# A change to a kernel

A Trainium2 kernel in raw Bass. Each change is traced through the code before it is run; then its result is given, and at the end why.

## The inputs

From the reference program:

~~~python
D_MODEL = 2048
BATCH = 1
SEQ = 256
DEPTH = 1
MIX_WIDTH = D_MODEL
ATTN_WIDTH = MIX_WIDTH // 2
SSM_WIDTH = MIX_WIDTH - ATTN_WIDTH
ATTN_HEAD_DIM = 128
ATTN_HEADS = ATTN_WIDTH // ATTN_HEAD_DIM
MOBA_BLOCK = 256
MOBA_TOPK = 3
Q_CHUNK = 32
SSM_HEAD_DIM = 64
SSM_HEADS = SSM_WIDTH // SSM_HEAD_DIM
SSM_GROUPS = 2
SSM_HEADS_PER_GROUP = SSM_HEADS // SSM_GROUPS
SSM_STATE = 128
SSM_CONV = 4
SSD_CHUNK = 128
XBC_WIDTH = SSM_WIDTH + 2 * SSM_GROUPS * SSM_STATE
IN_COLS = 3 * ATTN_WIDTH + SSM_WIDTH + XBC_WIDTH + SSM_HEADS
SPLIT_POINTS = (ATTN_WIDTH, 2 * ATTN_WIDTH, 3 * ATTN_WIDTH,
                3 * ATTN_WIDTH + SSM_WIDTH, 3 * ATTN_WIDTH + SSM_WIDTH + XBC_WIDTH)
D_FF = 5632
FFN_CONV = 3
EPS = 1e-6
ATTN_WIDTH_2 = D_MODEL // 2
HEAD_DIM_ATTN = 128
N_HEADS_ATTN = ATTN_WIDTH_2 // HEAD_DIM_ATTN
DILATION_PATTERNS = ((128, 1), (512, 4), (2048, 16))
RET_WIDTH = D_MODEL // 2
N_HEADS_RET = 4
RET_V_DIM = RET_WIDTH // N_HEADS_RET
RET_CHUNK = 128
def setup_inputs(seed=0):
    out = dict(first_inputs(seed))
    for name, value in second_inputs(seed + 1).items():
        if name != "x":
            out[name + "_2"] = value
    return out
def setup_inputs(seed=0):
    import zlib
    import numpy as np
    out = dict(_drawn_inputs(seed))
    spreads = {}
    factors = {'norm1_w': 2.876,
     'q_norm_w': 8.0,
     'k_norm_w': 8.0,
     'ssm_conv_b': 3.1,
     'ssm_norm_w': 4.646,
     'norm2_w': 4.511,
     'ffn_conv_b': 4.483,
     'norm_gain_2': 8.0,
     'b_ada_2': 4.977,
     'ret_decay_logit_f_2': 21.984,
     'final_gain_2': 23.03,
     'ret_decay_logit_b_2': 26.032}
    for name, (base, spread) in spreads.items():
        noise = np.random.default_rng([zlib.crc32(name.encode()), seed]).standard_normal(out[name].shape)
        drawn = base * np.exp(spread * noise) if base else spread * noise
        out[name] = __import__('jax').numpy.asarray(drawn.astype(out[name].dtype))
    for name, factor in factors.items():
        out[name] = (out[name] * factor).astype(out[name].dtype)
    return out
~~~

## The kernel

This version passes the check below. Parts that the changes do not touch are left out, as marked.

~~~python
from contextlib import ExitStack
import concourse.bass as bass
from concourse import mybir
F32 = mybir.dt.float32
F32R = mybir.dt.float32r
ALU = mybir.AluOpType
ACT = mybir.ActivationFunctionType
AX_X = mybir.AxisListType.X
P = 128
S = 256
D = 2048
DT = D // P
EPS = 1e-6
SCALE = float(P) ** -0.5
HEADS = 8
SSM_HEADS = 16
FF_TILES = 44
FF_GROUPS = FF_TILES // 4
# ... lines 19 to 21 left out
LEAD = 4
B_IN, B_OUT, B_FF = 0, 11, 15
B_IN2 = B_FF + 3 * FF_GROUPS
B_OUT2 = B_IN2 + 14
BLOCKS = B_OUT2 + 4
G_IN, G_OUT, G_FF = 0, 11, 15
# ... lines 28 to 34 stand in the diff
NAT, NAT2 = (9, 10), (6, 7, 10, 13)
CONVERTED = (80, 81, 82, 83, 87, 91)
OUT_TILES = [8, 9, 10, 11, 12, 13, 14, 15, 0, 1, 2, 3, 4, 5, 6, 7]
OUT_UNITS = ([(0, k) for k in range(5)] + [(1, k) for k in range(5)] + [(0, 5), (1, 5)] + [(0, 6), (0, 7), (1, 6), (1, 7)]
# ... lines 39 to 44 left out
COLS = dict(norm1=16, norm2=16, ssm_norm=8, q_norm=1, k_norm=1, gain2=16, final=16, b_ada=48,
            d_skip=8, ssm_conv=12 * 5, ffn_conv=88 * 4, dt_bias=1, a_log=1, decay=8, eps=1)
# ... lines 47 to 53 left out
ADA_FIRST = ADA_TILES - ADA_STEP * (FF_GROUPS - 1)
def build(nc, xT, weights, w_dt, w_ada, c_rows, params, const1, const2, rows, outT):
    ctx = ExitStack()
    with ctx:
        at = [(nc.sbuf_base + 127) // 128 * 128]
        def place(name, shape, dtype=F32, offset=None):
# ... lines 60 to 62 left out
            if offset is None:
# ... lines 64 to 69 left out
        X, _ = place("X", [P, DT, S])
# ... lines 71 to 79 left out
        cst, _ = place("cst", [P, 3 * P + 32])
        rb, _ = place("rb", [P, S])
        small, _ = place("small", [P, 512])
        modT, _ = place("modT", [P, 48])
        ones, ident, tri, ident32 = cst[:, 0:P], cst[:, P:2 * P], cst[:, 2 * P:3 * P], cst[:, 3 * P:]
# ... lines 85 to 98 left out
        HRT, _ = place("HRT", [P, 2, S], offset=o1)
        assert e <= area
        ACUM, _ = place("ACUM", [SSM_HEADS, 3, P], offset=area + 1024 * Q0)
# ... lines 102 to 117 left out
        SQX2, o = place("SQX2", [P, 2, 4, S], offset=o)
        ah2, o = place("ah2", [P, 4, S], F32R, offset=o)
        al2, o = place("al2", [P, 4, S], F32R, offset=o)
        TH, _ = place("TH", [P, 8, S], offset=area)
# ... lines 122 to 130 left out
        SQX4, _ = place("SQX4", [P, 2, 4, S], offset=ada_at)
        PS = ctx.enter_context(nc.psum_tensor("PS", [P, 8, 512], F32))
        def col(name, i=0, n=1):
            return prm[:, AT[name] + i:AT[name] + i + n]
        own = PS[:, 4:8, 0:S]
        rcol = small[:, 228:232].rearrange("p (k c) -> p k c", k=2)
# ... lines 137 to 160 left out
        s_warm = sem("s_warm")
# ... lines 162 to 165 left out
        s_sq, s_sum, s_ss, s_root, s_rb = (sem("s_sq"), sem("s_sum"), sem("s_ss"), sem("s_root"), sem("s_rb"))
        s_dve, s_act = sem("s_dve"), sem("s_act")
# ... lines 168 to 194 left out
        s_fold, s_own, s_near, s_far = sem("s_fold"), sem("s_own"), sem("s_near"), sem("s_far")
        s_rcol, s_icol, s_spread, s_gain = sem("s_rcol"), sem("s_icol"), sem("s_spread"), sem("s_gain")
# ... lines 197 to 199 left out
        def _(sp):
# ... lines 201 to 210 left out
            for n, (first, tiles) in enumerate(FINAL):
                sp.wait_ge(s_fin, n + 1)
                sp.dma_start(outT[:, first:first + tiles, :], X[:, first:first + tiles, :]).then_inc(s_out, 16)
# ... lines 214 to 219 left out
        def _(pool):
# ... lines 221 to 228 left out
            pool.wait_ge(s_qk, HEADS)
# ... lines 230 to 241 left out
        def _(act):
            links = [0]
            def link(ins):
                links[0] += 1
                ins.then_inc(s_act, 1)
                act.wait_ge(s_act, links[0])
            def split(blk, j):
                blk, j = blk + j // RAW, j % RAW
                act.wait_ge(s_raw[j], blk * 16 + 16)
                act.wait_ge(s_used, blk * RAW + j + 1)
                act.activation(whi[:, j % SPLIT, :], raw[:, j, :], ACT.Copy).then_inc(s_hi, 1)
# ... lines 253 to 255 left out
            def squares(k, c, buf):
                if k == 3 and c == 2:
                    act.activation(small[:, 241:242], col("eps"), ACT.Sqrt).then_inc(s_warm, 1)
                if k == 2 and c == 3:
                    act.wait_ge(s_al, FF_GROUPS)
# ... lines 261 to 270 left out
            def gained(t, squared):
                act.wait_ge(s_sq, squared)
                act.activation(X[:, t, :], X[:, t, :], ACT.Copy, scale=col("final", t)).then_inc(s_gain, 1)
            def root(k, n):
                act.wait_ge(s_ss, k + 1)
                act.activation(rb[:, :], PS[:, 4, 0:S], ACT.Sqrt, bias=col("eps"), scale=1.0 / n).then_inc(s_root, 1)
            def column_root(k):
                act.wait_ge(s_ss, k + 1)
                act.activation(rcol[:, k - 2, :], PS[:, 2 * late_par[k - 2], 0:2], ACT.Sqrt, bias=col("eps"),
                               scale=1.0 / D).then_inc(s_rcol, 1)
            def scaled_hi(name, first, end):
                for t in range(first, end):
                    act.activation(gh[:, t, :], X[:, t, :], ACT.Copy, scale=col(name, t)).then_inc(s_gh, 1)
            act.dma_start(prm[:, :], params).then_inc(s_prm, 16)
            act.dma_start(cst[:, :], const1[:, 0:3 * P + 32]).then_inc(s_cst, 16)
            act.wait_ge(s_prm, 16)
            act.activation(small[:, 240:241], col("eps"), ACT.Copy).then_inc(s_warm, 1)
            for u in range(DT // 2):
# ... lines 289 to 291 left out
                for t in (2 * u, 2 * u + 1):
                    act.activation(gh[:, t, :], X[:, t, :], ACT.Copy, scale=col("norm1", t)).then_inc(s_gh, 1)
# ... lines 294 to 299 left out
            def ssm_base(g, t):
# ... lines 301 to 304 left out
                act.activation(conv_acc[:, t, :], U[:, 4 * g + t, 3:3 + S], ACT.Identity,
                               bias=col("ssm_conv", w), scale=col("ssm_conv", w + 4)).then_inc(s_base, 1)
# ... lines 307 to 312 left out
            def head_squares(b, k):
# ... lines 314 to 318 left out
                first = (Q1 if b else Q0) + 4 * k
                act.activation(HSQ[:, :, k, :], QKVZ[:, first:first + 4, :], ACT.Square).then_inc(s_nsq, 1)
            def head_root(b):
# ... lines 322 to 324 left out
                act.activation(HRT[:, :, :], PS[:, 7, :].rearrange("p (c d) -> p c d", c=2), ACT.Sqrt,
                               bias=col("eps"), scale=1.0 / P).then_inc(s_nrt, 1)
            def attention(step, h, layer):
                H = layer * HEADS + h
                SB, PTS = (SB2, PTS2) if layer else (SB1, PTS1)
                if step == 1:
                    act.wait_ge(s_nm, H + 1)
                    for b in range(2):
                        k = 2 * (h % 2) + b
                        rows = SB[:, h % 2, b, :] if layer else seen(h, b)
                        act.activation(rows, rows, ACT.Exp, bias=small[:, k:k + 1],
                                       accum_out=small[:, 4 + k:5 + k]).then_inc(s_exp, 1)
# ... lines 337 to 363 left out
            def slot1(n):
# ... lines 365 to 374 left out
                if n == 13:
                    act.wait_ge(s_sp, 1)
                    act.activation(DTW[:, 2, :], DTW[:, 1, :], ACT.Exp, scale=-1.0).then_inc(s_spe, 1)
                    act.activation(small[:, 168:169], col("a_log"), ACT.Exp).then_inc(s_spe, 1)
# ... lines 379 to 385 stand in the diff
                    act.activation(ACUM[:, 2, :], PS[0:16, 7, S + P:2 * S], ACT.Copy).then_inc(s_at, 1)
                if n == 67:
                    act.wait_ge(s_crow, 16)
# ... lines 389 to 397 left out
                for g in range(2):
# ... lines 399 to 401 left out
                    if n == 57:
                        act.wait_ge(s_ysum, g + 1)
                        act.activation(YB[:, g, :], PS[:, 6 + g, 0:S], ACT.Sqrt, bias=col("eps"), scale=1.0 / 512
                                       ).then_inc(s_yrt, 1)
                for b in range(2):
                    if n - NORMS[b] in (-2, -1):
                        head_squares(b, n - NORMS[b] + 2)
                    if n == NORMS[b]:
# ... lines 410 to 416 left out
                attention_slot(n, ATT0, 0, 8, 0)
            for n in range(IN_SLOTS):
                split(B_IN, LEAD + n)
                slot1(n)
            for s in range(32):
                split(B_OUT, LEAD + s)
                slot1(IN_SLOTS + s)
                if s in (13, 15, 23, 31):
                    c = (13, 15, 23, 31).index(s)
                    act.wait_ge(s_evac, G_OUT + c + 3)
                    squares(1, c, SQX2)
# ... lines 428 to 444 left out
            split(B_FF + 1, LEAD)
            act.wait_ge(s_evac, G_FF + 1 + 2)
            ffn_base(0, False)
            for j in range(1, 8):
                split(B_FF + 1, LEAD + j)
            split(B_FF + 2, LEAD)
            act.wait_ge(s_evac, G_FF + 2 + 2)
            ffn_base(0, True)
            def ffn(i):
                blk = i * 3 + (B_FF - 1)
                grp = i * 6 + (G_FF - 4)
                silu_at, hi_at = (2, 6) if i is first else (0, 3)
                for j in range(8):
                    if j or i is not first:
                        split(blk, LEAD + j)
# ... lines 460 to 463 left out
                split(blk + 1, LEAD)
                act.wait_ge(s_evac, grp + 3)
                ffn_base(i, False)
                for j in range(1, 8):
                    split(blk + 1, LEAD + j)
                split(blk + 2, LEAD)
                act.wait_ge(s_evac, grp + 4)
                ffn_base(i, True)
                for j in range(1, 8):
                    split(blk + 2, LEAD + j)
                    if i is last and j == 2:
                        ffn_silu(i)
                    if i is last and j == 5:
                        ffn_hi(i, ah2)
            first, last = 1, FF_GROUPS - 1
            ffn(first)
            with act.Fori(2, last) as i:
                ffn(i)
            ffn(last)
            for d in range(4):
# ... lines 484 to 494 stand in the diff
                act.activation(gh[:, t, :], TH[:, t % 8, :], ACT.Identity, bias=modT[:, t:t + 1]).then_inc(s_gh, 1)
                if t in TURNS:
                    split(B_IN2 - 1, LEAD + 6 + TURNS.index(t))
            act.dma_start(c2[:, :, :, :], const2).then_inc(s_c2, 16)
            def slot2(n):
                if n in (16, 17):
                    gate_silu(QB, ZA2 + 4 * (n - 16), G_IN2 + 2 + 2, s_zs)
                if n in (32, 33):
                    gate_silu(QB, ZR2 + 4 * (n - 32), G_IN2 + 4 + 2, s_zs)
                if n in (36, 38, 40, 42):
# ... lines 505 to 509 left out
                    for k in range(2):
                        act.activation(E12[:, k, :, :], c2[:, 2 + k, :, :], ACT.Exp,
                                       scale=small[:, 248 + 4 * k + r:249 + 4 * k + r]).then_inc(s_de, 1)
                for r in range(RET_HEADS):
# ... lines 514 to 520 left out
                    if step == 6:
                        act.wait_ge(s_rsum, r + 1)
                        act.activation(VS2[:, r % 2, :, :], PS[:, 7, 0:S].rearrange("p (c d) -> p c d", c=2), ACT.Sqrt,
                                       bias=col("eps"), scale=1.0 / S).then_inc(s_rrt, 1)
# ... lines 525 to 530 left out
            for n in range(IN2_SLOTS):
                if n >= len(TURNS) - 2:
                    split(B_IN2, LEAD + n)
                if n % 8 == 7:
                    g = n // 8
                    act.wait_ge(s_used, 8 * B_IN2 + n + 1 + SPLIT)
                    act.activation(QB[:, 4 * g:4 * g + 4, :], acc_tiles((G_IN2 + g) % 2), ACT.Copy).then_inc(s_evac, 1)
                slot2(n)
            for s in range(32):
                if s < 28:
                    split(B_OUT2, LEAD + s)
                slot2(IN2_SLOTS + s)
                if s in (14, 16, 24, 31):
# ... lines 544 to 546 left out
                    squares(3, c, SQX4)
# ... lines 548 to 551 left out
            act.wait_ge(s_spread, 3)
            act.activation(rb[:, :], own[:, 0, :], ACT.Copy).then_inc(s_copy, 1)
        @block.vector
        def _(dve):
            links = [0]
            def link(ins):
                links[0] += 1
                ins.then_inc(s_dve, 1)
                dve.wait_ge(s_dve, links[0])
            def split(blk, j):
                blk, j = blk + j // RAW, j % RAW
                dve.wait_ge(s_hi, blk * RAW + j + 1)
                dve.tensor_tensor(wlo[:, j % SPLIT, :], raw[:, j, :], whi[:, j % SPLIT, :].bitcast(F32),
                                  ALU.subtract).then_inc(s_lo, 1)
# ... lines 566 to 571 left out
            def add_to_x(last, grp, par, first):
                finished(last, grp)
                x = X[:, first:first + 4, :]
                dve.tensor_tensor(x, acc_tiles(par), x, ALU.add).then_inc(s_evac, 1)
# ... lines 576 to 580 left out
            def sum_chunk(k, c, buf):
# ... lines 582 to 584 left out
                dve.tensor_tensor(buf[:, 0, :, :], buf[:, 0, :, :], buf[:, 1, :, :], ALU.add).then_inc(s_sum, 1)
            def fold(k, c, buf):
                dve.wait_ge(s_sum, SUMS[k] + c)
                link(dve.tensor_tensor(buf[:, 0, 0:2, :], buf[:, 0, 0:2, :], buf[:, 0, 2:4, :], ALU.add))
                dve.tensor_tensor(buf[:, 0, 0, :], buf[:, 0, 0, :], buf[:, 0, 1, :], ALU.add).then_inc(s_fold, 1)
            def near(k, t, buf, count):
                dve.wait_ge(s_sq, SQUARES[k] + 4 + t)
                dve.wait_ge(s_near, count)
                dve.wait_ge(s_fold, k + 1)
                dve.tensor_tensor(buf[:, 0, 0, :], buf[:, 0, 0, :], near_tile(k, t), ALU.add).then_inc(s_near, 1)
            def column_inverse(k):
                dve.wait_ge(s_rcol, k - 1)
                dve.reciprocal(rcol[:, k - 2, :], rcol[:, k - 2, :]).then_inc(s_icol, 1)
                dve.wait_ge(s_spread, k - 1)
            def inverse_root(k):
                dve.wait_ge(s_root, k + 1)
                dve.reciprocal(rb[:, :], rb[:, :]).then_inc(s_rb, 1)
# ... lines 602 to 639 left out
            def dt_steps(n):
# ... lines 641 to 652 left out
                if n == 14:
                    dve.wait_ge(s_spe, 1)
                    dve.tensor_scalar(W[3], W[2], 1.0, None, ALU.add).then_inc(s_sp, 1)
# ... lines 656 to 668 left out
                if n == 16:
                    dve.wait_ge(s_spe, 2)
                    dve.tensor_scalar(W[3][:, 0:S], W[1][:, 0:S], small[:, 168:169], -1.0, ALU.mult, ALU.mult).then_inc(s_la, 1)
                if n == 20:
                    dve.wait_ge(s_dtr, 1)
                    dve.tensor_copy(small[:, 16:48], PS[:, 5, 0:32]).then_inc(s_dts, 1)
                    dve.tensor_copy(small[:, 88:120], PS[:, 5, 32:64]).then_inc(s_dts, 1)
            NB = small[:, 176:224].rearrange("p (k h) -> p k h", k=3)
            def bias_steps():
# ... lines 678 to 682 left out
                dve.tensor_tensor(NB[:, 1, :], PS[:, 7, 32:48], NB[:, 0, :], ALU.add).then_inc(s_nb, 1)
# ... lines 684 to 712 left out
            def ssm_out(j):
# ... lines 714 to 717 left out
                dve.scalar_tensor_tensor(YB[:, j % 2, :], U[:, j, 3:3 + S], col("d_skip", j), PS[:, 6 + j % 2, 0:S],
                                         ALU.mult, ALU.add).then_inc(s_yo, 1)
# ... lines 720 to 728 left out
            def head_inverse(b):
                dve.wait_ge(s_nrt, b + 1)
                dve.reciprocal(HRT[:, :, :], HRT[:, :, :]).then_inc(s_inv, 1)
            def q_factors(b):
                dve.wait_ge(s_rq, b + 1)
                if b == 0:
                    dve.tensor_tensor(qk_norm, col("q_norm"), col("k_norm"), ALU.mult).then_inc(s_rqc, 1)
# ... lines 736 to 738 left out
            def k_norm(h):
                dve.wait_ge(s_kb, h // 4 + 1)
                dve.wait_ge(s_rqc, 1)
                t = QKVZ[:, head_tile(K0, K1, h), :]
                dve.scalar_tensor_tensor(t, t, qk_norm, PS[:, 5 + h % 4 // 2, S * (h % 2):S * (h % 2) + S],
                                         ALU.mult, ALU.mult).then_inc(s_qk, 1)
            def attention(step, h, layer):
                H = layer * HEADS + h
                SB = SB2 if layer else SB1
                if step == 0:
# ... lines 749 to 757 left out
                    if layer:
                        dve.scalar_tensor_tensor(SB[:, h % 2, :, :], PS[:, 4, :].rearrange("p (c d) -> p c d", c=2),
                                                 SCALE, SB[:, h % 2, :, :], ALU.mult, ALU.add).then_inc(s_sb, 1)
                        dve.wait_ge(s_sb, H + 1)
                        dve.tensor_reduce(small[:, k:k + 2], SB[:, h % 2, :, :], AX_X, ALU.max, negate=True
                                          ).then_inc(s_nm, 1)
                    else:
                        dve.wait_ge(s_rqc, 2 + h // 4)
                        for c, at in enumerate((slice(0, P), slice(P, 3 * P))):
                            ins = dve.scalar_tensor_tensor(seen(h, c), PS[:, 4, at], q_col(h, c), mask[:, at],
                                                           ALU.mult, ALU.add)
                        ins.then_inc(s_sb, 1)
                        dve.wait_ge(s_sb, H + 1)
                        dve.tensor_reduce(small[:, k:k + 1], seen(h, 0), AX_X, ALU.max, negate=True)
                        dve.tensor_reduce(small[:, k + 1:k + 2], seen(h, 1), AX_X, ALU.max, negate=True).then_inc(s_nm, 1)
                if step == 1:
                    k = 2 * (h % 2)
                    dve.wait_ge(s_exp, 2 * H + 2)
                    link(dve.reciprocal(small[:, 8 + k:10 + k], small[:, 4 + k:6 + k]))
                    for b in range(2):
                        rows = SB[:, h % 2, b, :] if layer else seen(h, b)
                        dve.tensor_scalar(rows, rows, small[:, 8 + k + b:9 + k + b], None, ALU.mult).then_inc(s_pn, 1)
# ... lines 780 to 801 left out
            def slot1(n):
# ... lines 803 to 806 left out
                if n == 5:
                    dve.wait_ge(s_wdt, 16)
                    dve.tensor_tensor(wdt[:, :, :], wdt[:, :, :], col("norm1", 0, DT).unsqueeze(2).to_broadcast([P, DT, 32]),
                                      ALU.mult).then_inc(s_wdtn, 1)
                g, j = n // 8 - 1, n % 8
# ... lines 812 to 818 stand in the diff
                    spread_x(n - 24)
                if n in (32, 33):
                    masked(n - 32)
# ... lines 822 to 827 left out
                if n in (54, 55):
                    dve.wait_ge(s_ysq, n - 53)
                    y = SQY[n - 54]
                    link(dve.tensor_tensor(y[:, 0:2, :], y[:, 0:2, :], y[:, 2:4, :], ALU.add))
                    dve.tensor_tensor(y[:, 0, :], y[:, 0, :], y[:, 1, :], ALU.add).then_inc(s_yf, 1)
                if n in (58, 59):
                    ssm_norm(n - 58)
# ... lines 835 to 845 stand in the diff
            def ada_first(k):
                if k == 0:
                    dve.wait_ge(s_c, 1)
# ... lines 849 to 852 left out
            for n in range(IN_SLOTS):
                split(B_IN, LEAD + n)
# ... lines 855 to 866 left out
            for s in range(32):
                split(B_OUT, LEAD + s)
# ... lines 869 to 871 left out
                if s in (13, 15, 23, 31):
                    c = (13, 15, 23, 31).index(s)
                    add_to_x(8 * B_OUT + s, G_OUT + c, (G_OUT + c) % 2, 4 * c)
                    if 0 < c < 3:
                        sum_chunk(1, c, SQX2)
# ... lines 877 to 885 left out
            def ffn_taps(i, val, t):
# ... lines 887 to 890 left out
                dve.scalar_tensor_tensor(dst[:, t, :], src[:, t, 1:1 + S], prm[:, bass.ds(k + 2, 1)], dst[:, t, :],
                                         ALU.mult, ALU.add).then_inc(s_ftap, 1)
                dve.wait_ge(s_ftap, i * 16 + (2 * (n + t) + 1))
                dve.scalar_tensor_tensor(dst[:, t, :], src[:, t, 0:S], prm[:, bass.ds(k + 1, 1)], dst[:, t, :],
                                         ALU.mult, ALU.add).then_inc(s_ftap, 1)
# ... lines 896 to 920 left out
            first, last = 1, FF_GROUPS - 1
# ... lines 922 to 927 left out
            def ffn(i):
# ... lines 929 to 931 left out
                product_at, lo_at = (5, 7) if i is first else (1, 5)
                for j in range(8):
                    split(blk, LEAD + j)
                    if i is first and j < 4:
# ... lines 936 to 943 left out
                for j in range(8):
                    split(blk + 1, LEAD + j)
# ... lines 946 to 950 left out
                for j in range(8):
                    split(blk + 2, LEAD + j)
                    if j % 2:
                        add_to_x(unit + (16 + j), grp + (2 + j // 2), (G_FF + j // 2) % 2, 4 * (j // 2))
                    if i is last and j == 5:
                        ffn_lo(i, ah2, al2)
                    taps = 0 if i is last else 2
                    if taps <= j < taps + 4:
                        ffn_taps(i, True, j - taps)
                    if i is last and j == 4:
                        ffn_product(i)
            ffn(first)
            with dve.Fori(2, last) as i:
# ... lines 964 to 966 left out
            link(dve.tensor_tensor(modT[:, :], modT[:, :], col("b_ada", 0, 48), ALU.add))
            dve.scalar_tensor_tensor(modT[:, 16:32], modT[:, 16:32], 1.0, col("gain2", 0, 16), ALU.add, ALU.mult
                                     ).then_inc(s_mt, 1)
            def last_add(t):
                if t < 3:
                    dve.wait_ge(s_own, t + 1)
                else:
                    finished(8 * B_IN2 - 1, G_IN2 - 1)
                dve.tensor_tensor(X[:, 12 + t, :], own[:, t, :], X[:, 12 + t, :], ALU.add).then_inc(s_tile, 1)
            for d in range(2):
                split(B_IN2 - 1, LEAD + 2 * d)
# ... lines 978 to 1001 stand in the diff
                        dve.wait_ge(s_gl, 2 * DT + 10 + t - 7)
                    dve.scalar_tensor_tensor(TH[:, t % 8, :], X[:, t, :], modT[:, 16 + t:17 + t], spread(2),
                                             ALU.mult, ALU.mult).then_inc(s_h, 1)
                if t:
                    k = t - 1
                    dve.wait_ge(s_gh, 2 * DT + 6 + k + 1)
                    dve.scalar_tensor_tensor(gl[:, k, :], TH[:, k % 8, :], modT[:, k:k + 1], gh[:, k, :].bitcast(F32),
                                             ALU.add, ALU.subtract).then_inc(s_gl, 1)
                    if k in TURNS:
                        split(B_IN2 - 1, LEAD + 6 + TURNS.index(k))
            def decays(r):
# ... lines 1013 to 1015 left out
                for k in range(2):
                    dve.tensor_tensor(E12[:, k, :, :], E12[:, k, :, :], c2[:, 4 + k, :, :], ALU.mult).then_inc(s_dve, 1)
                links[0] += 2
                dve.wait_ge(s_dve, links[0])
                dve.tensor_tensor(DM[:, r, :, :], E12[:, 0, :, :], E12[:, 1, :, :], ALU.add).then_inc(s_dm, 1)
# ... lines 1021 to 1032 left out
            def gated(r):
                dve.wait_ge(s_rrt, r + 1)
                link(dve.reciprocal(VS2[:, r % 2, :, :], VS2[:, r % 2, :, :]))
# ... lines 1036 to 1041 left out
            def slot2(n):
                if n in (36, 38, 40, 42):
                    decays((n - 36) // 2)
                for r in range(RET_HEADS):
# ... lines 1046 to 1050 left out
                    if step == 3:
                        dve.wait_ge(s_rsq, r + 1)
                        both = SQR[:, r % 2, :, :]
                        dve.tensor_tensor(both[:, 0, :], both[:, 0, :], both[:, 1, :], ALU.add).then_inc(s_rf, 1)
# ... lines 1055 to 1060 left out
            for n in range(IN2_SLOTS):
                if n >= len(TURNS) - 2:
                    split(B_IN2, LEAD + n)
                slot2(n)
            for s in range(32):
                if s < 28:
                    split(B_OUT2, LEAD + s)
                slot2(IN2_SLOTS + s)
                if s in (13, 15, 23, 31):
                    c = (13, 15, 23, 31).index(s)
                    if c == 3:
                        fold(3, 2, SQX4)
                    else:
                        finished(8 * B_OUT2 + s, G_OUT2 + c)
                    for t in range(4):
# ... lines 1076 to 1079 left out
                            if t < 3:
                                dve.wait_ge(s_own, 3 + t + 1)
                            else:
                                finished(8 * B_OUT2 + s, G_OUT2 + c)
# ... lines 1084 to 1090 stand in the diff
                if s in (16, 24):
                    sum_chunk(3, (16, 24).index(s) + 1, SQX4)
            column_inverse(3)
            dve.wait_ge(s_gain, 15)
            for first, tiles in FINAL + ((12, 3),):
                x = X[:, first:first + tiles, :]
                dve.tensor_tensor(x, x, spread(3).unsqueeze(1).to_broadcast([P, tiles, S]), ALU.mult).then_inc(s_fin, 1)
            dve.scalar_tensor_tensor(X[:, 15, :], X[:, 15, :], col("final", 15), spread(3), ALU.mult, ALU.mult
                                     ).then_inc(s_fin, 1)
        @block.tensor
        def _(pe):
            def product(b, out, tiles, first, last, hi, lo, apart=False, ready=None):
                for half in range(2):
                    kt = tiles[half]
                    if ready is not None:
                        pe.wait_ge(s_gl, ready(kt))
                    for t in range(4):
                        w = slice(512 * half + P * t, 512 * half + P * t + P)
                        pe.matmul(out[:, t, :], whi[:, b, w], hi[:, kt, :], start=first and half == 0 and (apart or t % 2 == 0),
# ... lines 1110 to 1115 left out
            def product_high_first(out, need):
                for kt in range(2):
                    pe.wait_ge(s_gh, 2 * DT + 6 + kt + 1)
                    for w, x in ((whi, gh), (wlo, gh), (whi, gl)):
                        if x is gl:
                            pe.wait_ge(s_gl, need(kt))
                        for t in range(4):
                            at = 512 * kt + P * t
                            mm = pe.matmul(out[:, t, :], w[:, 0, at:at + P], x[:, kt, :],
                                           start=kt == 0 and w is whi and x is gh and t % 2 == 0, stop=False,
                                           skip_group_check=True)
                mm.then_inc(s_used, 1)
            def product_nat(b, par, tiles, first, last):
                for half in range(2):
                    kt, w = tiles[half], slice(512 * half, 512 * half + 512)
                    for c in range(2):
                        out, m = PS[:, 2 * par + c, :], slice(P * c, P * c + P)
                        pe.matmul(out, gh[:, kt, m], whi[:, b, w], start=first and half == 0, stop=False,
# ... lines 1134 to 1138 left out
            def group(unit, j0, units, grp, par, hi, lo, need):
                pe.wait_ge(s_evac, grp + 1)
                for u in range(units):
                    pe.wait_ge(s_lo, unit + (u + 1))
                    if need is not None:
                        pe.wait_ge(s_gl, need(2 * u + 1))
                    product((j0 + u) % SPLIT, acc_tiles(par), (2 * u, 2 * u + 1), u == 0, u == units - 1, hi, lo)
            def last_pair(b, kts, first, unit, hi, lo):
                for t in range(4):
                    for u in range(2):
                        if t == 0:
                            pe.wait_ge(s_lo, unit + u + 1)
                        for half in range(2):
                            kt = kts[2 * u + half]
                            w = slice(512 * half + P * t, 512 * half + P * t + P)
                            pe.matmul(own[:, t, :], whi[:, b + u, w], hi[:, kt, :], start=first and u == 0 and half == 0,
# ... lines 1155 to 1158 left out
                                           stop=(u == 1 and half == 1), skip_group_check=True)
                        if t == 3:
                            mm.then_inc(s_used, 1)
                    if t < 3:
# ... lines 1163 to 1173 stand in the diff
                    for c in range(2):
                        mm = pe.matmul(at[:, c:c + 1], src[:, P * c:P * c + P], ones[:, 0:1], start=(n == 0 and c == 0),
                                       stop=(n == len(order) - 1), skip_group_check=True)
                mm.then_inc(s_ss, 1)
                pe.wait_ge(s_icol, k - 1)
                for out in (spread(k), own[:, 0, :])[0:k - 1]:
                    for c in range(2):
                        mm = pe.matmul(out[:, P * c:P * c + P], rcol[:, k - 2, c:c + 1].to_broadcast([P, P]), ident,
                                       start=(c == 0), stop=(c == 1), skip_group_check=True)
                    mm.then_inc(s_spread, 1)
                if k == 2:
# ... lines 1185 to 1191 stand in the diff
                g, u = n // 8, n % 8
                if u == 0:
                    pe.wait_ge(s_evac, grp + g + 1)
                pe.wait_ge(s_lo, 8 * blk + n + 1)
# ... lines 1196 to 1198 left out
                if blk == B_IN2 and n == 0:
# ... lines 1200 to 1211 left out
            def sum_squares(k, buf):
                pe.wait_ge(s_fold, k + 1)
                if k:
                    pe.wait_ge(s_root, k)
# ... lines 1216 to 1220 left out
            def attention(step, h, layer):
                H = layer * HEADS + h
# ... lines 1223 to 1231 left out
                if step == 4:
                    if layer:
                        pe.wait_ge(s_rrt, RET_HEADS)
                    else:
                        pe.wait_ge(s_qk, HEADS)
# ... lines 1237 to 1239 left out
                    for c in range(2):
                        for b in range(2 if layer else c + 1):
                            src = SB[:, h % 2, c, P * b:P * b + P] if layer else seen(h, c)[:, P * b:P * b + P]
                            at = S * b + (P * c if layer or not b else 0)
                            mm = pe.transpose(PS[:, 5, at:at + P], src, ident)
# ... lines 1245 to 1247 left out
            def scores(h, layer, q, k, parts):
                H = layer * HEADS + h
                for c in parts:
                    if c == 0:
                        if layer:
                            pe.wait_ge(s_evac, (G_IN2 + 10 if h < 4 else G_IN2 + 13) + 2)
# ... lines 1254 to 1261 left out
            def weighted(h, layer, PTS, v, parts):
                H = layer * HEADS + h
                for b in parts:
                    if b == 1:
                        pe.wait_ge(s_pts, H + 1)
                        if layer:
                            pe.wait_ge(s_evac, (G_IN2 + 11 if h < 4 else G_OUT2) + 2)
# ... lines 1269 to 1276 left out
                    first = 0 if layer else P * b
                    mm = pe.matmul(PS[:, 6, first:S], v(b, P * (h % 4)), PTS[:, h % 2, b, 0:S - first],
# ... lines 1279 to 1281 left out
            def first_heads(n):
                def head(step):
                    h, odd = divmod(n - ATT0 - step, 2)
                    return h if not odd and 0 <= h < HEADS else None
                new, mid, old = head(0), head(4), head(6)
                if mid is not None:
                    attention(4, mid, 0)
                for part in range(2):
                    if new is not None:
                        scores(new, 0, QKVZ[:, head_tile(Q0, Q1, new), :], QKVZ[:, head_tile(K0, K1, new), :], (part,))
                    if old is not None:
# ... lines 1293 to 1298 left out
            def slot1(n):
# ... lines 1300 to 1312 left out
                if n == 20:
                    pe.wait_ge(s_la, 1)
                    for k, src in enumerate((W1, W3)):
                        for c in range(2):
# ... lines 1317 to 1323 stand in the diff
                    pe.matmul(PS[:, 7, 32:48], ones, LA[:, 0, :], start=True, stop=True)
                    pe.wait_ge(s_rb, 1)
                    for c in range(2):
                        pe.matmul(PS[:, 7, 48 + c:49 + c], rb[:, P * c:P * c + P], ident[:, 0:1], start=True, stop=True)
# ... lines 1328 to 1330 left out
                if 24 <= n < 32 and n % 2:
                    pe.wait_ge(s_silu, 2)
                    for j in (n - 25, n - 24):
                        if j >= 2:
                            pe.wait_ge(s_xd, 2 * j - 2)
                        for c in range(2):
                            mm = pe.transpose(PS[:, 4 + j % 2, P * c:P * c + P], U[:, j, 3 + P * c:3 + P * c + P], ident)
# ... lines 1338 to 1364 left out
                for b in range(2):
                    if n == NORMS[b]:
# ... lines 1367 to 1369 left out
                        else:
                            pe.wait_ge(s_yrt, 2)
                        for h in range(4):
# ... lines 1373 to 1379 stand in the diff
                        mm.then_inc(s_rq, 1)
                        if b:
                            pe.wait_ge(s_qk, 4 * b)
                        for h in range(4):
                            mm = pe.matmul(PS[:, 5 + h // 2, S * (h % 2):S * (h % 2) + S],
                                           ident[:, 32 * h:32 * h + 1].to_broadcast([P, P]), HRT[:, 1, :], start=True, stop=True,
# ... lines 1386 to 1391 stand in the diff
                stream_in(B_IN, G_IN, n, lambda kt: kt + 1)
                slot1(n)
            for s in range(32):
# ... lines 1395 to 1398 left out
            sum_squares(1, SQX2)
            whole(B_FF + 1, G_FF + 1, (G_FF + 1) % 2, need_ff)
            def down(i, unit, grp, hi=ah, lo=al):
# ... lines 1402 to 1424 stand in the diff
                        pe.wait_ge(s_evac, G_IN2 + 8 + 2)
                        if r:
                            pe.wait_ge(s_rm, r)
# ... lines 1428 to 1449 left out
            for n in range(IN2_SLOTS):
                stream_in(B_IN2, G_IN2, n, lambda kt: before + kt + 1)
# ... lines 1452 to 1456 left out
            column_squares(3, SQX4)
# ... lines 1458 to 1465 left out
def kernel(**inputs):
# ... lines 1467 to 1476 left out
    for i in range(FF_GROUPS + 1):
        if i < FF_GROUPS:
            parts += [gates[i], gates[FF_GROUPS + i]]
# ... lines 1480 to 1492 left out
    table = dict(norm1=_cols(a["norm1_w"][0]), norm2=_cols(a["norm2_w"][0]), ssm_norm=_cols(a["ssm_norm_w"][0]),
# ... lines 1494 to 1498 left out
                 eps=np.full((P, 1), EPS, f))
# ... lines 1500 to 1524 left out
~~~

## The check

Each version is built for the chip and then run in the instruction-level simulator with its race detector on. The run must end, and the outputs must be finite and agree with the reference within bounds. A version can fail by a data race, a semaphore race, a deadlock, NaN or inf, wrong values, a read of memory that it has not written, or a refusal by the build. The simulator fills memory that was never written with NaN and refuses most reads of bytes that still belong to an earlier tile.

## Change 1, to the kernel above

~~~diff
--- before.py
+++ after.py
@@ -28,7 +28,7 @@
 G_IN2 = G_FF + 6 * FF_GROUPS
 G_OUT2 = G_IN2 + 14
 IN_SLOTS, IN2_SLOTS = 8 * 11, 8 * 14
-NORMS = (62, 74)
+NORMS, SPREADS = (62, 74), (66, 77)
 ATT0, ATT2, ATT3, RET0 = 78, 84, 108, 64
 Z, Q0, K0, Q1, K1, V0, V1 = 0, 8, 12, 16, 20, 24, 28
 ZA2, ZR2, QR2, KR2, VR2, Q02, K02, V02, Q12, K12, V12 = 0, 8, 16, 20, 24, 32, 36, 40, 44, 48, 52
@@ -379,7 +379,7 @@
                 if n == 14:
                     act.wait_ge(s_sp, 2)
                     act.activation(DTW[:, 4, :], DTW[:, 3, :], ACT.Ln).then_inc(s_spl, 1)
-                if n == 22:
+                if n == 23:
                     act.wait_ge(s_ac, 1)
                     act.activation(ACUM[:, 0:2, :], PS[0:16, 7, S:2 * S].rearrange("p (k l) -> p k l", k=2), ACT.Copy
                                    ).then_inc(s_at, 1)
@@ -484,11 +484,11 @@
                 if d < 3:
                     split(B_IN2 - 1, LEAD + 2 * d)
                     split(B_IN2 - 1, LEAD + 2 * d + 1)
-                if d == 2:
-                    act.activation(small[:, 241:242], col("eps"), ACT.Sqrt).then_inc(s_warm, 1)
                 if d < 3:
                     act.wait_ge(s_evac, G_IN2 - 4 + d + 3)
                 squares(2, d, SQX2)
+                if d == 2:
+                    act.activation(small[:, 241:242], col("eps"), ACT.Sqrt).then_inc(s_warm, 1)
             column_root(2)
             for t in range(DT):
                 act.wait_ge(s_h, t + 1)
@@ -812,7 +812,7 @@
                 if 0 <= g < 3 and 1 <= j < 5:
                     ssm_taps(g, j - 1)
                 dt_steps(n)
-                if n == 23:
+                if n == 24:
                     bias_steps()
                 if 24 <= n < 32 and n % 2:
                     spread_x(n - 25)
@@ -835,11 +835,11 @@
                 for b in range(2):
                     if n == NORMS[b] + 1:
                         head_inverse(b)
-                    if n == NORMS[b] + 3:
+                    if n == SPREADS[b]:
                         q_factors(b)
-                    if n - NORMS[b] in (3, 4):
+                    if n - SPREADS[b] in (0, 1):
                         for h in range(2):
-                            k_norm(4 * b + 2 * (n - NORMS[b] - 3) + h)
+                            k_norm(4 * b + 2 * (n - SPREADS[b]) + h)
                 if n in CONVERTED:
                     converted(CONVERTED.index(n), DT, QKVZ, Z, Q0)
                 attention_slot(n, ATT0, 0, 8, 0)
@@ -978,24 +978,27 @@
                 split(B_IN2 - 1, LEAD + 2 * d + 1)
                 add_to_x(8 * (B_IN2 - 1) + 2 * d + 1, G_IN2 - 4 + d, (G_IN2 - 4 + d) % 2, 4 * d)
             sum_chunk(2, 1, SQX2)
+            add_to_x(8 * (B_IN2 - 1) + 5, G_IN2 - 2, (G_IN2 - 2) % 2, 8)
             fold(2, 1, SQX2)
-            add_to_x(8 * (B_IN2 - 1) + 5, G_IN2 - 2, (G_IN2 - 2) % 2, 8)
             last_add(0)
-            split(B_IN2 - 1, LEAD + 4)
-            last_add(1)
             dve.wait_ge(s_sq, SQUARES[2] + 3)
             link(dve.tensor_tensor(SQX2[:, 1, 0:2, :], SQX2[:, 1, 0:2, :], SQX2[:, 1, 2:4, :], ALU.add))
-            link(dve.tensor_tensor(SQX2[:, 1, 0, :], SQX2[:, 1, 0, :], SQX2[:, 1, 1, :], ALU.add))
+            last_add(1)
+            dve.tensor_tensor(SQX2[:, 1, 0, :], SQX2[:, 1, 0, :], SQX2[:, 1, 1, :], ALU.add).then_inc(s_dve, 1)
+            links[0] += 1
             last_add(2)
-            last_add(3)
+            dve.wait_ge(s_dve, links[0])
             dve.wait_ge(s_fold, 3)
             dve.tensor_tensor(SQX2[:, 0, 0, :], SQX2[:, 0, 0, :], SQX2[:, 1, 0, :], ALU.add).then_inc(s_near, 1)
-            near(2, 0, SQX2, 1)
-            split(B_IN2 - 1, LEAD + 5)
+            last_add(3)
             dve.wait_ge(s_tile, 4)
             dve.sem_inc(s_evac, 1)
+            split(B_IN2 - 1, LEAD + 4)
             dve.wait_ge(s_mt, 1)
-            column_inverse(2)
+            dve.wait_ge(s_rcol, 1)
+            dve.reciprocal(rcol[:, 0, :], rcol[:, 0, :]).then_inc(s_icol, 1)
+            split(B_IN2 - 1, LEAD + 5)
+            dve.wait_ge(s_spread, 1)
             for t in range(DT + 1):
                 if t < DT:
                     if t >= 8:
@@ -1084,7 +1087,7 @@
                         dve.scalar_tensor_tensor(X[:, k, :], acc[:, t, :], modT[:, 32 + k:33 + k], X[:, k, :], ALU.mult,
                                                  ALU.add).then_inc(s_tile if c == 3 else s_part, 1)
                         if c == 3 and t in (1, 2):
-                            near(3, t - 1, SQX4, 1 + t)
+                            near(3, t - 1, SQX4, t)
                     if c < 3:
                         dve.wait_ge(s_part, 4 * c + 4)
                         dve.sem_inc(s_evac, 1)
@@ -1163,11 +1166,11 @@
                         mm.then_inc(s_own, 1)
             def column_squares(k, buf):
                 at = PS[:, 2 * late_par[k - 2], 0:2]
-                order = (1, 2, 3, None) if k == 2 else (None, 2, 3)
+                order = (0, 1, 2, None, 3) if k == 2 else (None, 2, 3)
                 for n, t in enumerate(order):
                     if t is None:
                         src = buf[:, 0, 0, :]
-                        pe.wait_ge(s_near, 2 * (k - 1))
+                        pe.wait_ge(s_near, 2 * k - 3)
                     else:
                         src = near_tile(k, t)
                         pe.wait_ge(s_sq, SQUARES[k] + 4 + t)
@@ -1185,7 +1188,7 @@
                     idle(2)
             def idle(n):
                 for _ in range(n):
-                    pe.matmul(PS[:, 4, 0:S], ident, cst[:, 0:S], start=True, stop=True)
+                    pe.matmul(PS[:, 4, 0:S], ident, cst[:, 16:16 + S], start=True, stop=True)
             def whole(blk, grp, par, need):
                 group(blk * 8, 0, 8, grp, par, gh, gl, need)
             def stream_in(blk, grp, n, need):
@@ -1317,7 +1320,7 @@
                             mm = pe.transpose(PS[:, 5, 32 * k + 16 * c:32 * k + 16 * c + 16], src[0:16, P * c:P * c + P],
                                               ident[0:16, 0:16])
                     mm.then_inc(s_dtr, 1)
-                if n == 22:
+                if n == 23:
                     pe.wait_ge(s_dts, 2)
                     for c in range(2):
                         pe.matmul(PS[:, 7, 16 * c:16 * c + 16], tri, LA[:, c, :], start=True, stop=True)
@@ -1373,7 +1376,7 @@
                             mm = pe.matmul(PS[32 * h:32 * h + 32, 7, :], ones[:, 0:32], HSQ[:, h, :, :], start=True, stop=True,
                                            skip_group_check=True)
                         mm.then_inc(s_nr, 1)
-                    if n == NORMS[b] + 3:
+                    if n == SPREADS[b]:
                         pe.wait_ge(s_inv, b + 1)
                         for c in range(2):
                             mm = pe.transpose(PS[:, 7, P * c:P * c + P], HRT[:, 0, P * c:P * c + P], ident)
@@ -1386,6 +1389,8 @@
                                            skip_group_check=True)
                         mm.then_inc(s_kb, 1)
                 first_heads(n)
+                if n == ATT0 + 2 * HEADS + 5:
+                    idle(2)
             W1, W3 = DTW[:, 1, :], DTW[:, 3, :]
             LA = small[:, 88:120].rearrange("p (c h) -> p c h", c=2)
             for n in range(IN_SLOTS):
@@ -1402,23 +1407,14 @@
                 pe.wait_ge(s_al, i + 1)
                 for d in range(4 if hi is ah else 3):
                     group(unit + 2 * d, 2 * d, 2, grp + d, (G_FF + d) % 2, hi, lo, None)
-            def round_of(i):
+            with pe.Fori(1, FF_GROUPS) as i:
                 whole(i * 3 + (B_FF - 1), i * 6 + (G_FF - 4), G_FF % 2, need_ff)
                 whole(i * 3 + B_FF, i * 6 + (G_FF - 3), (G_FF + 1) % 2, need_ff)
-                if i is first:
-                    pe.wait_ge(s_root, 2)
-                    idle(2)
                 down(i - 1, i * 24 + 8 * (B_FF + 1), i * 6 + (G_FF - 2))
-            first = 1
-            round_of(first)
-            with pe.Fori(2, FF_GROUPS) as i:
-                round_of(i)
             down(FF_GROUPS - 1, 8 * (B_IN2 - 1), G_IN2 - 4, ah2, al2)
             last_pair(2, range(4), True, 8 * B_IN2 - 2, ah2, al2)
             column_squares(2, SQX2)
             def slot2(n):
-                if n == 2:
-                    idle(2)
                 for r in reversed(range(RET_HEADS)):
                     step = n - (RET0 + 2 * r)
                     if step == 0:
~~~

### Trace

1. The hunks, in order.
 - Constants: `SPREADS = (66, 77)` is added.
 - ACT slot 22 becomes 23: the `ACUM` copies from bank 7, on `s_ac` and `s_at`.
 - ACT late loop: the Sqrt warm-up into `small[:,241]` (`s_warm`) moves behind `squares(2, 2, ...)`.
 - DVE: `bias_steps` moves from 23 to 24 (bank 7, `NB`).
 - DVE: `q_factors` and `k_norm` use `SPREADS` (banks 5, 6, 7; `s_rq`, `s_qk`).
 - DVE late sums are reordered (`SQX2`, X tiles 8 to 15, `s_fold`, `s_near`, `s_tile`, `s_evac`, `s_lo`, `rcol`), and `near(2, 0, ...)` goes.
 - `near(3, ...)` waits on count `t` instead of `1 + t`.
 - PE `column_squares`: new order, and the `s_near` threshold becomes `2 * k - 3`.
 - PE `idle` reads `cst[:, 16:16 + S]`.
 - PE slot 22 becomes 23 (bank 7).
 - PE spread moves to `SPREADS[b]`.
 - PE gains `idle(2)` at slot `ATT0 + 2 * HEADS + 5` (bank 4).
 - PE FFN: `round_of` becomes one `Fori(1, FF_GROUPS)`, and the `s_root` wait and two `idle` calls go.

2. SPREADS. The old slots were 62+3=65 and 74+3=77, so only b=0 moves, to 66. On PE the transposes follow `pe.wait_ge(s_inv, b + 1)`, and `head_inverse` stays at 63. On DVE, `q_factors(0)` and `k_norm(0), (1)` run at 66, and `k_norm(2), (3)` at 67, from `4*b + 2*(n - SPREADS[b]) + h`. For b=1, slots 77 and 78 give heads 4 to 7 as before. Could b=1 overwrite bank 5 or 6 early? PE waits `s_qk >= 4` before those products at 77, which closes it. Bank 7 is rewritten at 74; the guard before it is partly left out, but it is semaphore-based and DVE's read is still eight slots earlier. Attention starts at 78 with its scores in bank 4. Some PE lines between slots 32 and 62 and beyond (1338 to 1364) are left out, so another use of banks 5 or 6 at 66 to 67 cannot be excluded, and nothing printed shows one.

3. Slot 23. PE waits `s_dts >= 2`, raised by DVE at slot 20, then writes bank 7 and raises `s_ac`. ACT at 23 waits `s_ac >= 1`; DVE takes `bias_steps` at 24. Can this cycle? PE at unit 23 needs `s_lo` for unit 23, split by ACT and DVE at n=19, and `s_rb >= 1`, which belongs to the early root. Neither follows the ACT wait at 23. The next PE use of banks 4 and 5 is the transposes at slot 25; bank 5 columns 0 to 63 were copied before `s_dts` reached 2. `spread_x` starts at DVE slot 25, after `bias_steps`. `dt_steps` precedes `bias_steps` in a slot, and its last printed branch is n=20. No cycle appears.

4. ACT warm-up. It still raises `s_warm` once, and its input `col("eps")` has been resident since the first loads. `small[:,241]` is written by ACT alone in the printed lines. Closed.

5. Which weight slots do the delayed splits 4 and 5 need? `group` uses `(j0 + u) % SPLIT`, and `last_pair(2, ...)` holds units j=6, 7 in slots 2, 3, which fits SPLIT=4. `LEAD + 4` and `LEAD + 5` are units 0 and 1 of block B_IN2, in slots 0 and 1. `last_pair` needs `s_lo` for units 8*B_IN2-2 and -1, produced as `LEAD + 2` and `LEAD + 3` in the `range(2)` loop, before the change point. The later `s_lo` increments still arrive in order 4, 5, then TURNS.

6. Can split 5, now behind `s_rcol`, deadlock? The chain to `s_rcol` is: ACT `column_root(2)` waits `s_ss >= 3`; PE raises it after all five terms; those need `s_near >= 1` and `s_sq` for four tiles; those need `last_add(0..3)` on DVE, all issued earlier. PE reads unit 0 only in `stream_in`, after `column_squares(2)`. ACT did its halves of splits 4 and 5 at d=2. After `s_icol` PE produces `s_spread` with no new `s_lo`. The chain ends.

7. DVE sum order. `sum_chunk(2, 1)` leaves chunks 0 and 1 in `SQX2[:, 0]`; `add_to_x(..., 8)` then raises `s_evac`, letting ACT square chunk 2. Fold reads only half 0. DVE waits `SQUARES[2] + 3`, and `link` orders the first halving of half 1. The second halving raises `s_dve` by hand with `links[0] += 1`; `last_add(2)` runs in between on X; then `dve.wait_ge(s_dve, links[0])` and `s_fold >= 3` stand before the sum. The Trainium skill's Vector engine page says its pipeline flush does not make a same-engine read-after-write safe; these waits supply the ordering. `s_near` becomes 1.

8. PE terms for k=2: tiles 0, 1, 2, the folded sum, tile 3. Is anything missing or counted twice? Chunks 0 to 2 are in the fold; the removed `near(2, 0)` is replaced by PE reading `near_tile(2, 0)` on `s_sq >= SQUARES[2] + 4`. Each of the 16 tiles counts once. Start is only n=0, c=0, so column 1 meets cleared bits and overwrites; the later terms add, as the Trainium skill's PSUM page states. The accumulator bank lies in 0 to 3; could `add_to_x(..., 8)` still be reading it? The tile-0 square is on ACT behind `squares(2, 2)`, which waited for that add's `s_evac`, so the `s_sq` wait carries the order.

9. Does PE wait on something DVE issues later? The folded term needs `s_near`, issued before `last_add(3)`, and tile 3 follows it. Of PE, `last_add(3)` needs only `last_pair` finished, which precedes `column_squares`. Closed.

10. `s_near` for k=3: one increment came from k=2. `near(3, 0, SQX4, 1)` passes at 1 and gives 2; `near(3, 1, SQX4, 2)` gives 3; PE waits `2*3 - 3 = 3`. Its order `(None, 2, 3)` needs tiles 0 and 1 folded, which 3 proves. The inlined reciprocal matches `column_inverse(2)`: `s_rcol` 1, `rcol[:, 0]`, `s_spread` 1.

11. `idle`: columns 16 to 271 lie inside the 416 of `cst`, all loaded by the one `const1` copy. The output is a legal 256 columns of bank 4.

12. The new idle is at slot 78+16+5 = 99. The last head has scores at 78+14=92, step 4 at 96, step 6 at 98. Could DVE still read bank 4 for head 7? At 96 PE transposes `seen(7, c)`, which DVE normalised after reading bank 4; the wait is in lines left out, but at 98 `weighted` prints `s_pts >= H + 1`, downstream of those transposes. Nothing at 99 is open in bank 4 in the printed code: attention uses 5 and 6, the output products 0 to 3, and `sum_squares(1)` comes later on PE with ACT's `root(1)` behind it.

13. The removed `s_root >= 2` wait guarded the `idle` that left with it. Does anything else rely on it? The next printed PE write of bank 4 is `last_pair`, after ten rounds whose `s_al` and `s_evac` waits lie far downstream; ACT, in program order, issued `root(1)` well before its later squares. The removed idle in `slot2` raised no semaphore.

14. `Fori(1, FF_GROUPS)` covers 1 to 10, as the peeled 1 plus 2 to 10 did; ACT's `Fori(2, last)` followed by `ffn(last)` confirms the exclusive end. At i=1, `down(0, 24 + 8*(B_FF+1), 6 + G_FF - 2)` gives the same values. Bank parity uses only constants.

15. No fault was found in the printed lines. The riskiest new access is PE's read of `near_tile(2, 0)` with the lowered `s_near` count; it is closed by `pe.wait_ge(s_sq, SQUARES[k] + 4 + t)` and by the count of 1, then 3. What remains is an unseen user of banks 4 to 7 near slots 66 and 99, or an unseen wait on `s_near`. The forecast is a pass.

Verdict before the run: it passes the check (chance of passing: 83 in 100).

### Result

The version passed the check. It also gave the right result on a Trainium2 chip.

## Why change 1 passed

A near version deadlocked:

~~~text
DeadlockException: Deadlock detected!
simulate(): machine quiescent with 46 timeline(s) still parked — deadlock:
  core 0 I-12296: parked on SemWait { wait: SyncWait { sync_type: semaphore, id: 221, ant_name: Some("s_near"), wait_mode: sem_ge_imm, wait_value: Some(3), wait_reg: None }, receive_overhead_ns: 29 }
  core 0 I-198: parked on SemWait { wait: SyncWait { sync_type: semaphore, id: 205, ant_name: Some("s_fin"), wait_mode: sem_ge_imm, wait_value: Some(1), wait_reg: None }, receive_overhead_ns: 0 }
[cut]
~~~

From that version to this one:

~~~diff
--- before.py
+++ after.py
@@ -1088,5 +1088,5 @@
                                                  ALU.add).then_inc(s_tile if c == 3 else s_part, 1)
                         if c == 3 and t in (1, 2):
-                            near(3, t - 1, SQX4, 1 + t)
+                            near(3, t - 1, SQX4, t)
                     if c < 3:
                         dve.wait_ge(s_part, 4 * c + 4)
~~~

The place most easily broken is the `s_near` count. Before the change, `s_near` reached 2 in round k=2: once from the sum of the two halves, once from `near(2, 0, SQX2, 1)`. The change removes the second increment and lets the tensor engine read tile 0 directly, so round 2 ends at 1 and every later threshold must fall by one.

Here they all do. `near(3, t - 1, SQX4, t)` waits for 1 and then 2, raising the count to 2 and 3. `pe.wait_ge(s_near, 2 * k - 3)` asks for 1 in round 2 and 3 in round 3. These counts come from the code.

The near version kept `near(3, t - 1, SQX4, 1 + t)`. Its first wait is for 2 while the count is 1, and the only later increments stand behind that wait on the same engine, so nothing raises it.

The message shows I-12296 parked on `s_near` at value 3, likely the tensor engine's wait in `column_squares(3, SQX4)`, and I-198 parked on `s_fin` at 1, the output wait. The vector engine's own wait for 2 is likely among the cut lines. The rule, from the code: a wait needs increments that add up to the value it names, issued where that wait does not block them.

The trace in hindsight. The forecast was right. Step 10 decided it: one increment from round 2, then 2 and 3, against the tensor engine's 3. Step 8 supplied the other half, that tile 0 is counted once without `near(2, 0, ...)`.



Step 5's "SPLIT=4", step 8's "The accumulator bank lies in 0 to 3" (`late_par`) and parts of steps 2 and 12 rested on left-out lines. The passing simulator run settles the doubt about unseen users of banks 4 to 7 near slots 66 and 99, and about an unseen wait on `s_near`, for that check; the chip run separately gave the right result.

To carry over. When a change removes one increment of a semaphore that is counted over several rounds, recompute every later threshold on it, including those inside helpers called with a count argument, on both the engine that raises it and the engine that waits.
